# A change to a kernel

A Trainium2 kernel in Tile for eight cores. Each change is traced through the code before it is run; then its result is given, and at the end why.

## The inputs

From the reference program:

~~~python
D_MODEL = 1024
BATCH = 1
SEQ = 1024
DEPTH = 1
GRID_W = 64
CTX_LEN = 256
D_MIX = D_MODEL
D_SGU = D_MIX // 2
SGU_HEADS = 4
SGU_HEAD_DIM = D_SGU // SGU_HEADS
CHUNK = 128
D_LRU = D_MIX - D_SGU
LRU_HEADS = 8
LRU_HEAD_DIM = D_LRU // LRU_HEADS
CONV_W = 4
CONV_PAD = (1, 2)
RG_C = 8.0
N_EXPERTS = 16
EC_FACTOR = 2
D_EXPERT = 2048
N_MOD = 6
D_IN = 2 * D_SGU + 2 * D_LRU
EPS = 1e-6
kernel_name = "hybrid_sgu_rglru_ecmoe_dit"
_drawn_inputs = setup_float32
def setup_float32(seed: int = 0) -> dict:
    key = jax.random.key(0)
    ks = jax.random.split(key, 32)
    f32 = jnp.float32
    def nrm(k, shape, scale):
        return jax.random.normal(k, shape, f32) * scale
    a0 = jax.random.uniform(ks[20], (DEPTH, 2, D_LRU), f32, 0.9, 0.999)
    p = a0 ** (1.0 / RG_C)
    rg_lam = jnp.log(p) - jnp.log1p(-p)
    return {
        "x": nrm(ks[0], (BATCH, SEQ, D_MODEL), 1.0),
        "c": nrm(ks[1], (BATCH, D_MODEL), 1.0),
        "ctx": nrm(ks[2], (BATCH, CTX_LEN, D_MODEL), 1.0),
        "c_ctx": nrm(ks[3], (D_MODEL,), 1.0),
        "w_mod": nrm(ks[4], (DEPTH, D_MODEL, N_MOD * D_MODEL), 0.5 * D_MODEL ** -0.5),
        "b_mod": nrm(ks[5], (DEPTH, N_MOD * D_MODEL), 0.02),
        "norm1_g": 1.0 + nrm(ks[6], (DEPTH, D_MODEL), 0.02),
        "norm2_g": 1.0 + nrm(ks[7], (DEPTH, D_MODEL), 0.02),
        "w_in": nrm(ks[8], (DEPTH, D_MODEL, D_IN), D_MODEL ** -0.5),
        "sgu_g": 1.0 + nrm(ks[9], (DEPTH, D_SGU), 0.02),
        "sgu_w": nrm(ks[10], (DEPTH, SGU_HEADS, CHUNK, CHUNK), CHUNK ** -0.5),
        "sgu_b": 1.0 + nrm(ks[11], (DEPTH, SGU_HEADS, CHUNK), 0.02),
        "conv_w": nrm(ks[12], (DEPTH, CONV_W, D_LRU), CONV_W ** -0.5),
        "conv_b": nrm(ks[13], (DEPTH, D_LRU), 0.02),
        "rg_wa": nrm(ks[14], (DEPTH, 2, LRU_HEADS, LRU_HEAD_DIM, LRU_HEAD_DIM), LRU_HEAD_DIM ** -0.5),
        "rg_ba": nrm(ks[15], (DEPTH, 2, D_LRU), 0.02),
        "rg_wi": nrm(ks[16], (DEPTH, 2, LRU_HEADS, LRU_HEAD_DIM, LRU_HEAD_DIM), LRU_HEAD_DIM ** -0.5),
        "rg_bi": nrm(ks[17], (DEPTH, 2, D_LRU), 0.02),
        "rg_lam": rg_lam,
        "w_out": nrm(ks[18], (DEPTH, D_MIX, D_MODEL), D_MIX ** -0.5),
        "w_router": nrm(ks[19], (DEPTH, D_MODEL, N_EXPERTS), D_MODEL ** -0.5),
        "w1": nrm(ks[21], (DEPTH, N_EXPERTS, D_MODEL, D_EXPERT), D_MODEL ** -0.5),
        "w3": nrm(ks[22], (DEPTH, N_EXPERTS, D_MODEL, D_EXPERT), D_MODEL ** -0.5),
        "w2": nrm(ks[23], (DEPTH, N_EXPERTS, D_EXPERT, D_MODEL), D_EXPERT ** -0.5),
        "final_g": 1.0 + nrm(ks[24], (D_MODEL,), 0.02),
    }
def setup_float32(seed=0):
    import zlib
    import numpy as np
    out = dict(_drawn_inputs(seed))
    spreads = {}
    factors = {'norm1_g': 4.958,
     'norm2_g': 8.0,
     'sgu_g': 8.0,
     'sgu_b': 8.0,
     'rg_ba': 8.0,
     'rg_bi': 8.0,
     'final_g': 2.839}
    for name, (base, spread) in spreads.items():
        noise = np.random.default_rng([zlib.crc32(name.encode()), seed]).standard_normal(out[name].shape)
        drawn = base * np.exp(spread * noise) if base else spread * noise
        out[name] = __import__('jax').numpy.asarray(drawn.astype(out[name].dtype))
    for name, factor in factors.items():
        out[name] = (out[name] * factor).astype(out[name].dtype)
    return out
def setup_inputs():
    return {k: jnp.asarray(v).astype(jnp.bfloat16) for k, v in setup_float32(0).items()}
~~~

## The kernel

This version passes the check below.

~~~python
import ml_dtypes
import numpy as np
from concourse import bass, mybir
from concourse.replica_groups import get_cc_xor_peer_info
BF = mybir.dt.bfloat16
F32 = mybir.dt.float32
AF = mybir.ActivationFunctionType
ALU = mybir.AluOpType
AX = mybir.AxisListType
MESH = ("core_a", "core_b", "hbm")
RG = [list(range(8))]
EPS = 1e-6
NSLOT = 10
NLATE = 4
def input_shard_spec():
    return {
        "x": (None, MESH, None),
        "c": (None, MESH),
        "c_ctx": (MESH,),
        "w_mod": (None, MESH, None),
        "w1": (None, MESH, None, None),
        "w3": (None, MESH, None, None),
        "w2": (None, MESH, None, None),
    }
def _static_table():
    i = np.arange(128)
    ident = np.eye(128)
    iota = np.broadcast_to(i[None, :], (128, 128))
    later = -(i[None, :] <= i[:, None]).astype(np.float32)
    ones = np.ones((128, 128))
    return np.concatenate([ident, iota, later, ones], axis=1).astype(ml_dtypes.bfloat16)
def _core_table():
    t = np.zeros((8, 128, 68), np.float32)
    for r in range(8):
        t[r, :, 2 * r] = 1.0
        t[r, :, 16 + 2 * r + 1] = 1.0
        t[r, :, 32 + 7 + r] = 1.0
        t[r, :, 48 + 14 - r] = 1.0
        t[r, :, 64] = 0.0 if r == 0 else 1.0
        t[r, :, 65] = 0.0 if r == 7 else 1.0
    return t
def kernel(tc, ins, outs):
    nc = tc.nc
    out = outs[0]
    sync_dep = mybir.DependencyInfo(mybir.DependencyClass.Sync, mybir.DependencyReason.DATA)
    V, S, G, T = nc.vector, nc.scalar, nc.gpsimd, nc.tensor
    stat_d = nc.inline_tensor(_static_table(), name="stat_tab")
    core_d = nc.inline_tensor(_core_table(), name="core_tab")
    pid = nc.sync.partition_id()
    wpool_cm = tc.sbuf_pool(name="wts", bufs=1)
    wpool = wpool_cm.__enter__()
    cpool_cm = tc.sbuf_pool(name="keep", bufs=1)
    cp = cpool_cm.__enter__()
    ps_cm = tc.psum_pool(name="ps", bufs=6)
    pp = ps_cm.__enter__()
    def ps(shape=(128, 512), dt=F32):
        return pp.tile(list(shape), dt, name="ps", tag="ps", bufs=6)
    def acc(shape=(128, 512), dt=F32):
        return pp.tile(list(shape), dt, name="acc", tag="acc", bufs=2)
    def keep_warm(p, n, w=512):
        for _ in range(n):
            T.matmul(p[:, 0:w], lhsT=stat[:, 0:128], rhs=stat[:, 0:w], start=True, stop=True, skip_group_check=True)
    mix_cm = tc.sbuf_pool(name="mix", bufs=1)
    mp = mix_cm.__enter__()
    issued = []
    def wdma(o, i, q=nc.sync):
        d = q.dma_start(out=o, in_=i)
        if len(issued) >= 4:
            tc.add_manual_dep(d.ins, issued[-4].ins.name, sync_dep, reason="stream depth")
        issued.append(d)
    ms = tc.manual_schedule(engines={mybir.EngineType.PE, mybir.EngineType.Activation, mybir.EngineType.DVE, mybir.EngineType.Pool})
    ms.__enter__()
    t2 = dict(tag="t2", bufs=8)
    f5 = dict(tag="f5", bufs=6)
    hd = [slice(0, 4), slice(4, 8)]
    m1a = mp.tile([128, 8, 32], F32, name="m1a")
    m2a = mp.tile([128, 8, 32], F32, name="m2a")
    sall = mp.tile([128, 8, 32], F32, name="sall")
    h2a = cp.tile([128, 8, 1024], BF, name="h2a")
    ac = cp.tile([128, 8, 2], F32, name="ac")
    col = tc.collective(replica_groups=RG, shared_outs=[m1a[:], m2a[:], sall[:], h2a[:], ac[:]], sems=6)
    cc = col.__enter__()
    fg = cp.tile([128, 1024], BF, name="fg")
    eps_t = cp.tile([128, 2], F32, name="eps_t")
    V.memset(eps_t[:], EPS)
    half = cp.tile([128, 1], F32, name="half")
    V.memset(half[:], -0.5)
    ss = mp.tile([128, 2], F32, name="ss")
    V.memset(ss[:], 1.0)
    bd = mp.tile([128, 2, 8, 128], BF, name="bd")
    V.memset(bd[:], 0.0)
    AAH = mp.tile([128, 2, 8, 16], F32, name="AAH")
    Z = mp.tile([128, 8, 160], F32, name="Z")
    V.memset(Z[:], 0.0)
    Xp = mp.tile([128, 4, 169], BF, name="Xp")
    V.memset(Xp[:], 0.0)
    wm = mp.tile([128, 2048], BF, name="wm", tag="t4", bufs=1)
    warm = cp.tile([128, 2], F32, name="warm")
    S.activation(warm[:], eps_t[:], AF.Tanh)
    cc2 = mp.tile([128, 2], BF, name="cc2")
    nc.sync.dma_start(out=cc2[:, 0:1], in_=ins["c"].rearrange("o p -> p o"))
    nc.sync.dma_start(out=cc2[:, 1:2], in_=ins["c_ctx"].rearrange("(p o) -> p o", o=1))
    xt = mp.tile([128, 1024], BF, name="xt")
    nc.sync.dma_start(out=xt[:], in_=ins["x"][0])
    nc.sync.dma_start(out=wm[:], in_=ins["w_mod"][0, :, 0:2048])
    stat = cp.tile([128, 512], BF, name="stat")
    nc.gpsimd.dma_start(out=stat[:], in_=stat_d[:, :])
    vec = mp.tile([124, 128], BF, name="vec")
    row = 0
    rows = {}
    for nm, n in (("b_mod", 48), ("norm1_g", 8), ("rg_lam", 8), ("conv_w", 16), ("rg_ba", 8), ("rg_bi", 8),
                  ("conv_b", 4), ("norm2_g", 8), ("sgu_g", 4), ("final_g", 8), ("sgu_b", 4)):
        src = ins[nm][:] if len(ins[nm].shape) == 1 else ins[nm][0].flatten() if len(ins[nm].shape) > 2 else ins[nm][0]
        q = nc.gpsimd if row >= 80 else nc.scalar
        q.dma_start(out=vec[row:row + n, :], in_=src.rearrange("(n p) -> n p", p=128))
        rows[nm] = row
        row += n
    win = {}
    win_src = ins["w_in"][0].rearrange("(k p) f -> p k f", p=128)
    def load_win(c0):
        if c0 != 1024:
            win[c0] = wpool.tile([128, 8, 512], BF, name="wch", tag="wch", bufs=NSLOT)
        for k in range(4 if c0 == 1024 else 0, 8, 2):
            wdma(win[c0][:, k:k + 2, :], win_src[:, k:k + 2, c0:c0 + 512])
    win[1024] = wpool.tile([128, 8, 512], BF, name="wch", tag="wch", bufs=NSLOT)
    wdma(win[1024][:, 0:2, :], win_src[:, 0:2, 1024:1536])
    ct = mp.tile([35, 1024], BF, name="ct")
    ctx = ins["ctx"][0]
    nc.sync.dma_start(out=ct[1:33, :], in_=ctx[bass.ds(pid * 32, 32), :])
    nc.sync.dma_start(out=ct[0:1, :], in_=ctx[bass.ds((pid * 32 + 255) % 256, 1), :])
    nc.sync.dma_start(out=ct[33:35, :], in_=ctx[bass.ds((pid * 32 + 32) % 256, 2), :])
    ident = stat[:, 0:128]
    iota = stat[:, 128:256]
    later = stat[:, 256:384]
    onesb = stat[:, 384:512]
    wdma(win[1024][:, 2:4, :], win_src[:, 2:4, 1024:1536], nc.scalar)
    th = mp.tile([128, 2], F32, name="th")
    S.activation(th[:], cc2[:], AF.Tanh, scale=0.5)
    sil = mp.tile([128, 2], F32, name="sil")
    V.scalar_tensor_tensor(out=sil[:], in0=th[:], scalar=1.0, in1=cc2[:], op0=ALU.add, op1=ALU.mult)
    sil4 = mp.tile([128, 2, 2], BF, name="sil4")
    V.tensor_scalar(out=sil4[:, 0, :], in0=sil[:], scalar1=0.5, scalar2=None, op0=ALU.mult)
    V.scalar_tensor_tensor(out=sil4[:, 1, :], in0=sil[:], scalar=0.5, in1=sil4[:, 0, :], op0=ALU.mult, op1=ALU.subtract)
    junk = mp.tile([128, 1024], BF, name="junk", **t2)
    cn = mp.tile([35, 1024], BF, name="cn", **t2)
    xT = mp.tile([128, 8, 128], BF, name="xT", **t2)
    rs = mp.tile([128, 2], F32, name="rs")
    S.activation(junk[:], xt[:], AF.Square, accum_out=ss[:, 0:1])
    S.activation(warm[:, 0:1], eps_t[:, 0:1], AF.Softplus)
    V.tensor_scalar(out=ss[:, 0:1], in0=ss[:, 0:1], scalar1=1.0 / 1024, scalar2=EPS, op0=ALU.mult, op1=ALU.add)
    G.tensor_tensor(out=rs[:, 0:1], in0=ss[:, 0:1], in1=half[:], op=ALU.pow)
    S.activation(junk[0:35, :], ct[:], AF.Square, accum_out=ss[0:35, 1:2])
    load_win(1024)
    ctab = cp.tile([128, 68], F32, name="ctab")
    nc.sync.dma_start(out=ctab[:], in_=core_d[bass.ds(pid, 1), :, :].rearrange("o p f -> p (o f)"))
    m1ps = ps((128, 16, 2, 2))
    for b in range(16):
        T.matmul(m1ps[:, b], lhsT=wm[:, 128 * b:128 * b + 128], rhs=sil4[:].rearrange("p a b -> p (a b)"), start=True, stop=True)
    m1 = mp.tile([128, 16, 2], F32, name="m1")
    def bcast(dst, src, k):
        cc.remote_dma_broadcast_einops(dst, src, remote_sem=cc.sems[k], repeat="R p f -> S p R f")
        cc.wait_inc(cc.sems[k], 16, acquire=[dst])
    identf = cp.tile([128, 128], F32, name="identf")
    G.tensor_copy(identf[:], ident)
    dg = mp.tile([128, 2, 128], BF, name="dg")
    V.tensor_scalar(out=dg[:, 0, :], in0=ident, scalar1=rs[:, 0:1], scalar2=None, op0=ALU.mult)
    V.scalar_tensor_tensor(out=dg[:, 1, :], in0=ident, scalar=rs[:, 0:1], in1=dg[:, 0, :], op0=ALU.mult, op1=ALU.subtract)
    V.tensor_copy(m1[:], m1ps[:, :, 0, :])
    m1_done = V.tensor_tensor(out=m1[:], in0=m1[:], in1=m1ps[:, :, 1, :], op=ALU.add)
    bcast(m1a[:], m1[:].rearrange("p a b -> p (a b)"), 0)
    first = True
    for gi, nm in enumerate(("rg_wa", "rg_wi")):
        for par in range(2):
            src = ins[nm][0].rearrange("d (j two) i o -> two i (d j) o", two=2)[par]
            dd = nc.sync.dma_start(out=bd[64 * par:64 * par + 64, gi, :, 64 * par:64 * par + 64], in_=src)
            if first:
                tc.add_manual_dep(dd.ins, m1_done.ins.name, sync_dep, reason="exchange first")
            first = False
    wm2 = wpool.tile([128, 4096], BF, name="wch", tag="wch", bufs=NSLOT)
    for k in range(4):
        wdma(wm2[:, 1024 * k:1024 * k + 1024], ins["w_mod"][0, :, 2048 + 1024 * k:3072 + 1024 * k])
    load_win(512)
    sw = mp.tile([128, 4, 128], BF, name="sw")
    nc.sync.dma_start(out=sw[:], in_=ins["sgu_w"][0].rearrange("h p q -> p h q"))
    load_win(1536)
    load_win(0)
    wr = mp.tile([128, 8, 16], BF, name="wr")
    nc.sync.dma_start(out=wr[:], in_=ins["w_router"][0].rearrange("(k p) e -> p k e", p=128))
    wout = [wpool.tile([128, 4, 1024], BF, name="wch", tag="wch", bufs=NSLOT) for _ in range(2)]
    wout_src = ins["w_out"][0].rearrange("(k p) f -> p k f", p=128)
    for k in range(8):
        wdma(wout[k // 4][:, k % 4, :], wout_src[:, k, :])
    order = []
    for e in range(2):
        order += [(nm, e, g) for g in range(4) for nm in ("w1", "w3")] + [("w2", e, g) for g in range(4)]
    chunks = {}
    def load_chunk(key, pool, tag, bufs):
        nm, e, g = key
        src = ins[nm][0, e].rearrange("(k p) f -> p k f", p=128)
        if nm == "w2":
            t = pool.tile([128, 4, 1024], BF, name=tag, tag=tag, bufs=bufs)
            for k in range(4):
                wdma(t[:, k, :], src[:, 4 * g + k, :])
        else:
            t = pool.tile([128, 8, 512], BF, name=tag, tag=tag, bufs=bufs)
            for k in range(0, 8, 2):
                wdma(t[:, k:k + 2, :], src[:, k:k + 2, 512 * g:512 * g + 512])
        chunks[key] = t
    vps = ps((128, 124), BF)
    T.transpose(vps[:], vec[:], ident[0:124, 0:124])
    cv = cp.tile([128, 124], F32, name="cv")
    V.tensor_copy(cv[:], vps[:])
    def vcol(nm, i, n=1):
        return cv[:, rows[nm] + i:rows[nm] + i + n]
    pxs = [ps((128, n, 128)) for n in (4, 3, 1)]
    px = [pxs[0][:, b] for b in range(4)] + [pxs[1][:, b] for b in range(3)] + [pxs[2][:, 0]]
    pc = ps((128, 8, 36), BF)
    for b in range(8):
        for q in range(2):
            T.matmul(px[b], lhsT=xt[:, 128 * b:128 * b + 128], rhs=dg[:, q, :], start=q == 0, stop=q == 1)
    V.tensor_scalar(out=ss[:, 1:2], in0=ss[:, 1:2], scalar1=1.0 / 1024, scalar2=EPS, op0=ALU.mult, op1=ALU.add)
    G.tensor_tensor(out=rs[:, 1:2], in0=ss[:, 1:2], in1=half[:], op=ALU.pow)
    kk = mp.tile([128, 8], F32, name="kk")
    S.activation(kk[:], vcol("rg_lam", 0, 8), AF.Softplus, scale=-1.0)
    S.activation(warm[:, 0:1], kk[:, 0:1], AF.Tanh)
    cwd = mp.tile([128, 16, 128], BF, name="cwd", tag="c4", bufs=1)
    for i in range(8, 16):
        G.tensor_scalar(out=cwd[:, i, :], in0=ident, scalar1=vcol("conv_w", i), scalar2=None, op0=ALU.mult)
    V.tensor_scalar(out=cn[:], in0=ct[:], scalar1=rs[0:35, 1:2], scalar2=None, op0=ALU.mult)
    wp = ps()
    keep_warm(wp, 3)
    for b in range(8):
        T.transpose(pc[:, b, 0:35], cn[:, 128 * b:128 * b + 128], ident[0:35, 0:35])
    psb = ps((128, 4, 128))
    for h in range(4):
        T.transpose(psb[:, h], vcol("sgu_b", h).to_broadcast([128, 128]), identf[:])
    keep_warm(wp, 4)
    msum = mp.tile([128, 16, 2], F32, name="msum")
    V.tensor_reduce(out=msum[:].rearrange("p a b -> p (a b)"), in_=m1a[:].rearrange("p r c -> p c r"), axis=AX.X, op=ALU.add)
    V.tensor_tensor(out=msum[:], in0=msum[:], in1=vcol("b_mod", 0, 16).unsqueeze(2).to_broadcast([128, 16, 2]), op=ALU.add)
    g1s = mp.tile([128, 8, 2], F32, name="g1s")
    V.scalar_tensor_tensor(out=g1s[:], in0=msum[:, 8:16, :], scalar=1.0, in1=vcol("norm1_g", 0, 8).unsqueeze(2).to_broadcast([128, 8, 2]), op0=ALU.add, op1=ALU.mult)
    hT = mp.tile([128, 8, 163], BF, name="hT")
    hc = mp.tile([128, 8, 35], F32, name="hc", **t2)
    V.tensor_tensor(out=hc[:], in0=pc[:, :, 0:35], in1=g1s[:, :, 1:2].to_broadcast([128, 8, 35]), op=ALU.mult)
    V.tensor_tensor(out=hT[:, :, 128:163], in0=hc[:], in1=msum[:, 0:8, 1:2].to_broadcast([128, 8, 35]), op=ALU.add)
    V.tensor_scalar(out=hT[:, :, 128:129], in0=hT[:, :, 128:129], scalar1=ctab[:, 64:65], scalar2=None, op0=ALU.mult)
    V.tensor_scalar(out=hT[:, :, 161:163], in0=hT[:, :, 161:163], scalar1=ctab[:, 65:66], scalar2=None, op0=ALU.mult)
    for b in (0, 1, 2, 3, 7):
        S.activation(hT[:, b, 0:128], px[b], AF.Identity, bias=msum[:, b, 0:1], scale=g1s[:, b, 0:1])
    for b in (4, 5, 6):
        V.tensor_scalar(out=hT[:, b, 0:128], in0=px[b], scalar1=g1s[:, b, 0:1], scalar2=msum[:, b, 0:1], op0=ALU.mult, op1=ALU.add)
    sb_b = mp.tile([128, 512], BF, name="sb_b")
    S.copy(sb_b[:], psb[:].rearrange("p a b -> p (a b)"))
    def taps(js):
        for j in js:
            for i in (j, 4 + j):
                V.tensor_scalar(out=cwd[:, i, :], in0=ident, scalar1=vcol("conv_w", i), scalar2=None, op0=ALU.mult)
    taps([0])
    V.tensor_scalar(out=kk[:], in0=kk[:], scalar1=-4.0, scalar2=None, op0=ALU.mult)
    C = mp.tile([128, 4, 160], F32, name="C")
    Cb = mp.tile([128, 4, 160], BF, name="Cb")
    def proj(j):
        p = ps((128, 163))
        for k in range(8):
            T.matmul(p[:], lhsT=win[1024][:, k, 128 * j:128 * j + 128], rhs=hT[:, k, :], start=k == 0, stop=k == 7)
        xv = Xp[:, j, 0:134].rearrange("p (a b) -> p a b", a=2)[:, :, 1:65]
        if j % 2:
            S.copy(xv, p[:, 0:128].rearrange("p (a b) -> p a b", a=2))
            S.copy(Xp[:, j, 134:169], p[:, 128:163])
        else:
            V.tensor_copy(xv, p[:, 0:128].rearrange("p (a b) -> p a b", a=2))
            V.tensor_copy(Xp[:, j, 134:169], p[:, 128:163])
    def conv(j):
        p = ps((128, 168))
        for w in range(4):
            T.matmul(p[:, 0:166], lhsT=cwd[:, 4 * w + j, :], rhs=Xp[:, j, w:w + 166], start=w == 0, stop=w == 3)
        cx, pv = C[:, j, 0:128].rearrange("p (a b) -> p a b", a=2), p[:, 0:134].rearrange("p (a b) -> p a b", a=2)[:, :, 0:64]
        if j % 2:
            V.tensor_scalar(out=cx, in0=pv, scalar1=vcol("conv_b", j), scalar2=None, op0=ALU.add)
            V.tensor_scalar(out=C[:, j, 128:160], in0=p[:, 134:166], scalar1=vcol("conv_b", j), scalar2=None, op0=ALU.add)
        else:
            S.activation(cx, pv, AF.Identity, bias=vcol("conv_b", j))
            S.activation(C[:, j, 128:160], p[:, 134:166], AF.Identity, bias=vcol("conv_b", j))
        V.tensor_copy(Cb[:, j], C[:, j])
    proj(0)
    taps([1, 2, 3])
    proj(1)
    conv(0)
    proj(2)
    conv(1)
    proj(3)
    conv(2)
    conv(3)
    thr = mp.tile([128, 8, 160], F32, name="thr", **f5)
    thi = mp.tile([128, 8, 160], F32, name="thi", **f5)
    def gate_mm(gi, d, dst):
        for h in range(2):
            p = ps((128, 2, 160))
            for jj in range(2):
                j = 2 * h + jj
                dj = 4 * d + j
                b = rows["rg_ba"] + 8 * gi + dj
                T.matmul(p[:, jj], lhsT=vec[:], rhs=ident[0:124, b:b + 1].to_broadcast([124, 160]), start=jj == 0, stop=False, skip_group_check=True)
                T.matmul(p[:, jj], lhsT=bd[:, gi, dj, :], rhs=Cb[:, j, :], start=False, stop=True, skip_group_check=True)
            S.activation(dst[:, 4 * d + 2 * h:4 * d + 2 * h + 2], p[:], AF.Tanh, scale=0.5)
    Y = mp.tile([128, 8, 160], F32, name="Y", **f5)
    A = mp.tile([128, 8, 160], F32, name="A", **f5)
    tt = mp.tile([128, 8, 160], F32, name="tt", **f5)
    A2 = mp.tile([128, 8, 160], F32, name="A2", **f5)
    CH = mp.tile([128, 2, 8, 160], F32, name="CH")
    smry = mp.tile([128, 2, 2, 8], F32, name="smry")
    def fl(t, d):
        v = t[:, 4 * d:4 * d + 4, :].rearrange("p j t -> p (j t)")
        return v if d == 0 else v[:, ::-1]
    def step_y(d):
        V.scalar_tensor_tensor(out=Y[:, hd[d]], in0=thr[:, hd[d]], scalar=1.0, in1=kk[:, hd[d]].unsqueeze(2).to_broadcast([128, 4, 160]), op0=ALU.add, op1=ALU.mult)
    gate_mm(0, 0, thr)
    step_y(0)
    gate_mm(0, 1, thr)
    step_y(1)
    p2 = ps((128, 32, 2))
    for b in range(32):
        T.matmul(p2[:, b], lhsT=wm2[:, 128 * b:128 * b + 128], rhs=sil4[:, :, 0], start=True, stop=True)
    m2 = mp.tile([128, 32], F32, name="m2")
    V.tensor_copy(m2[:], p2[:, :, 0])
    V.tensor_tensor(out=m2[:], in0=m2[:], in1=p2[:, :, 1], op=ALU.add)
    bcast(m2a[:], m2[:], 2)
    def product(d):
        V.tensor_tensor_scan(out=fl(CH[:, 0], d), data0=fl(A, d), data1=fl(Z, d), initial=0.0, op0=ALU.mult, op1=ALU.add)
    for d in range(2):
        S.activation(A[:, hd[d]], Y[:, hd[d]], AF.Exp)
        S.activation(A2[:, hd[d]], Y[:, hd[d]], AF.Exp, scale=2.0)
        S.activation(tt[:, hd[d]], Y[:, hd[d]], AF.Tanh, scale=-1.0)
        cl = (slice(0, 129, 128), slice(127, 160, 32))[d]
        G.tensor_copy(Z[:, hd[d], cl], A[:, hd[d], cl])
        G.memset(A[:, hd[d], cl], 0.0)
    for d in range(2):
        product(d)
        V.scalar_tensor_tensor(out=A2[:, hd[d]], in0=A2[:, hd[d]], scalar=1.0, in1=tt[:, hd[d]], op0=ALU.add, op1=ALU.mult)
    for d in range(2):
        gate_mm(1, d, thi)
        V.scalar_tensor_tensor(out=thi[:, hd[d]], in0=thi[:, hd[d]], scalar=1.0, in1=C[:], op0=ALU.add, op1=ALU.mult)
    for d in range(2):
        S.activation(tt[:, hd[d]], A2[:, hd[d]], AF.Sqrt)
    vp = acc()
    for k in range(8):
        T.matmul(vp[:], lhsT=hT[:, k, 0:128], rhs=win[512][:, k, :], start=k == 0, stop=k == 7)
    gxp = acc((128, 4, 128))
    for j in range(4):
        for k in range(8):
            T.matmul(gxp[:, j], lhsT=win[1536][:, k, 128 * j:128 * j + 128], rhs=hT[:, k, 0:128], start=k == 0, stop=k == 7)
    gup = ps((128, 4, 128))
    for j in range(4):
        for k in range(8):
            T.matmul(gup[:, j], lhsT=win[0][:, k, 128 * j:128 * j + 128], rhs=hT[:, k, 0:128], start=k == 0, stop=k == 7)
    for d in range(2):
        V.scalar_tensor_tensor(out=thi[:, hd[d]], in0=thi[:, hd[d]], scalar=0.5, in1=tt[:, hd[d]], op0=ALU.mult, op1=ALU.mult)
        V.tensor_tensor_scan(out=fl(CH[:, 1], d), data0=fl(A, d), data1=fl(thi, d), initial=0.0, op0=ALU.mult, op1=ALU.add)
    md = cp.tile([128, 32], F32, name="md")
    wrg = mp.tile([128, 8, 16], F32, name="wrg")
    m2t = wrg[:].rearrange("p (a b) e -> p a (b e)", a=4)
    G.tensor_tensor(out=m2t, in0=m2a[:, 0:4], in1=m2a[:, 4:8], op=ALU.add)
    G.tensor_tensor(out=m2t[:, 0:2], in0=m2t[:, 0:2], in1=m2t[:, 2:4], op=ALU.add)
    G.tensor_tensor(out=m2t[:, 0], in0=m2t[:, 0], in1=m2t[:, 1], op=ALU.add)
    G.tensor_tensor(out=md[:], in0=m2t[:, 0], in1=vcol("b_mod", 16, 32), op=ALU.add)
    G2 = cp.tile([128, 8], F32, name="G2")
    G.tensor_tensor(out=G2[:], in0=md[:, 16:24], in1=vcol("norm2_g", 0, 8), op=ALU.mult)
    G.tensor_tensor(out=G2[:], in0=G2[:], in1=vcol("norm2_g", 0, 8), op=ALU.add)
    wrf = mp.tile([128, 8, 16], F32, name="wrf")
    G.tensor_copy(wrf[:], wr[:])
    G.tensor_tensor(out=wrg[:], in0=wrf[:], in1=G2[:].unsqueeze(2).to_broadcast([128, 8, 16]), op=ALU.mult)
    plc = ps((128, 16))
    for b in range(8):
        T.matmul(plc[:], lhsT=md[:, 8 + b:9 + b].to_broadcast([128, 128]), rhs=wrf[:, b], start=b == 0, stop=b == 7)
    lc = mp.tile([128, 16], F32, name="lc")
    pg = [ps((128, 4, 128)) for _ in range(2)]
    for hb in range(2):
        for b in range(4):
            T.transpose(pg[hb][:, b], md[:, 24 + 4 * hb + b:25 + 4 * hb + b].to_broadcast([128, 128]), identf[:])
    gv = mp.tile([128, 512], F32, name="gv", **t2)
    gv2 = mp.tile([128, 512], F32, name="gv2", **t2)
    gxT = mp.tile([128, 4, 128], F32, name="gxT", **t2)
    guT = mp.tile([128, 4, 128], F32, name="guT", **t2)
    vss = mp.tile([128, 4], F32, name="vss")
    vrs = mp.tile([128, 4], F32, name="vrs")
    mixT = mp.tile([128, 8, 128], BF, name="mixT")
    GC = mp.tile([128, 8, 128], F32, name="GC", tag="t4", bufs=1)
    swT = mp.tile([128, 4, 128], BF, name="swT")
    vn = mp.tile([128, 4, 128], BF, name="vn")
    sT = mp.tile([128, 4, 128], F32, name="sT", **t2)
    G0 = mp.tile([128, 4, 128], F32, name="G0", **t2)
    G0b = mp.tile([128, 4, 128], BF, name="G0b", **t2)
    g2r = cp.tile([128, 1024], F32, name="g2r")
    S.activation(gv[:], vp[:], AF.Gelu_apprx_tanh)
    S.activation(gxT[:], gxp[:], AF.Gelu_apprx_tanh)
    S.activation(guT[:], gup[:], AF.Gelu_apprx_tanh)
    for h in range(4):
        S.activation(gv2[:, 128 * h:128 * h + 128], gv[:, 128 * h:128 * h + 128], AF.Square, accum_out=vss[:, h:h + 1])
    G.tensor_tensor(out=GC[:, hd[0]], in0=CH[:, 0, hd[0], 0:128], in1=gxT[:], op=ALU.mult)
    G.tensor_scalar(out=vss[:], in0=vss[:], scalar1=1.0 / 128, scalar2=EPS, op0=ALU.mult, op1=ALU.add)
    G.tensor_tensor(out=vrs[:], in0=vss[:], in1=half[:].to_broadcast([128, 4]), op=ALU.pow)
    for d in range(2):
        for q, cl in enumerate(((159, 127), (128, 0))[d]):
            V.tensor_copy(smry[:, :, q, hd[d]], CH[:, :, hd[d], cl])
    bcast(sall[:], smry[:].rearrange("p a q b -> p (a q b)"), 1)
    G.tensor_tensor(out=GC[:, hd[1]], in0=CH[:, 0, hd[1], 0:128], in1=gxT[:], op=ALU.mult)
    S.copy(lc[:], plc[:])
    pw = ps((128, 4, 128), BF)
    for h in range(4):
        T.transpose(pw[:, h], sw[:, h], ident)
    S.copy(swT[:], pw[:])
    pxT = ps((128, 8, 128), BF)
    for b in range(8):
        T.transpose(pxT[:, b], xt[:, 128 * b:128 * b + 128], ident)
    for hb in range(2):
        S.copy(g2r[:, 512 * hb:512 * hb + 512], pg[hb][:].rearrange("p a b -> p (a b)"))
    S.copy(xT[:], pxT[:])
    S.activation(warm[:, 1:2], xT[:, 0, 0:1], AF.Exp, scale=0.0)
    V.tensor_tensor(out=G0[:], in0=CH[:, 1, 0:4, 0:128], in1=CH[:, 1, 4:8, 0:128], op=ALU.add)
    V.tensor_tensor(out=G0b[:], in0=G0[:], in1=gxT[:], op=ALU.mult)
    V.tensor_tensor(out=vn[:], in0=gv[:].rearrange("p (h c) -> p h c", h=4), in1=vrs[:].unsqueeze(2).to_broadcast([128, 4, 128]), op=ALU.mult)
    keep_warm(ps(), 4)
    yps = [acc((128, 4, 128)) for _ in range(2)]
    def out_proj(w, k, rhs, first=False, last=False):
        for b in range(8):
            T.matmul(yps[b // 4][:, b % 4], lhsT=w[:, k, 128 * b:128 * b + 128], rhs=rhs, start=first and b % 4 == 0, stop=last, skip_group_check=True)
    out_proj(wout[1], 0, G0b[:, 0], first=True)
    sp_ = ps((128, 4, 128))
    for h in range(4):
        T.matmul(sp_[:, h], lhsT=vn[:, h], rhs=swT[:, h], start=True, stop=True)
    for k in range(1, 4):
        out_proj(wout[1], k, G0b[:, k])
    for h in range(4):
        V.scalar_tensor_tensor(out=sT[:, h], in0=sp_[:, h], scalar=vcol("sgu_g", h), in1=sb_b[:, 128 * h:128 * h + 128], op0=ALU.mult, op1=ALU.add)
        if h % 2:
            G.tensor_tensor(out=mixT[:, h - 1:h + 1], in0=sT[:, h - 1:h + 1], in1=guT[:, h - 1:h + 1], op=ALU.mult)
    for k in range(4):
        out_proj(wout[0], k, mixT[:, k])
    sv = sall[:].rearrange("p r (h q dj) -> p r h q dj", h=2, q=2)
    for ah in range(2):
        for d in range(2):
            src = sv[:, :, ah, :, 4 * d:4 * d + 4]
            if d:
                src = src[:, ::-1]
            V.tensor_copy(AAH[:, ah, 4 * d:4 * d + 4, :].rearrange("p j (q r) -> p j q r", q=2), src.rearrange("p r q j -> p j q r"))
        if ah == 0:
            V.memset(AAH[:, 0, :, 0:1], 0.0)
    stt_ = mp.tile([128, 8, 16], F32, name="stt_")
    V.tensor_tensor_scan(out=stt_[:].rearrange("p a b -> p (a b)"), data0=AAH[:, 0].rearrange("p a b -> p (a b)"), data1=AAH[:, 1].rearrange("p a b -> p (a b)"), initial=0.0, op0=ALU.mult, op1=ALU.add)
    V.tensor_tensor(out=stt_[:].rearrange("p (d j) s -> p d j s", d=2), in0=stt_[:].rearrange("p (d j) s -> p d j s", d=2), in1=ctab[:, 32:64].rearrange("p (d s) -> p d s", d=2).unsqueeze(2).to_broadcast([128, 2, 4, 16]), op=ALU.mult)
    carry = mp.tile([128, 8], F32, name="carry")
    V.tensor_reduce(out=carry[:], in_=stt_[:], axis=AX.X, op=ALU.add)
    lt = mp.tile([128, 4, 128], F32, name="lt", tag="c4", bufs=1)
    for j in range(4):
        S.activation(lt[:, j], GC[:, j], AF.Copy, scale=carry[:, j:j + 1])
        V.scalar_tensor_tensor(out=mixT[:, 4 + j], in0=GC[:, 4 + j], scalar=carry[:, 4 + j:5 + j], in1=lt[:, j], op0=ALU.mult, op1=ALU.add)
    x1T = mp.tile([128, 8, 128], F32, name="x1T", **f5)
    sq = mp.tile([128, 8, 128], BF, name="sq", **t2)
    for k in range(4):
        out_proj(wout[1], k, mixT[:, 4 + k], last=k == 3)
    sp2 = ps((128, 1))
    lg = ps((128, 16))
    for b in (4, 5):
        S.activation(x1T[:, b], yps[1][:, b - 4], AF.Copy, scale=md[:, b:b + 1])
        G.tensor_tensor(out=x1T[:, b], in0=x1T[:, b], in1=xT[:, b], op=ALU.add)
    border = (0, 1, 2, 3, 6, 7, 4, 5)
    for b in (0, 1, 2, 3, 6, 7):
        V.scalar_tensor_tensor(out=x1T[:, b], in0=yps[b // 4][:, b % 4], scalar=md[:, b:b + 1], in1=xT[:, b], op0=ALU.mult, op1=ALU.add)
    for b in border:
        if b > 5:
            V.tensor_tensor(out=sq[:, b], in0=x1T[:, b], in1=x1T[:, b], op=ALU.mult)
        else:
            S.activation(sq[:, b], x1T[:, b], AF.Square)
        T.matmul(lg[:], lhsT=x1T[:, b], rhs=wrg[:, b], start=b == 0, stop=b == 5)
    for b in range(8):
        T.matmul(sp2[:], lhsT=sq[:, b], rhs=onesb[:, 0:1], start=b == 0, stop=b == 7)
    s2 = mp.tile([128, 1], F32, name="s2")
    V.tensor_scalar(out=s2[:], in0=sp2[:], scalar1=1.0 / 1024, scalar2=EPS, op0=ALU.mult, op1=ALU.add)
    r2 = mp.tile([128, 1], F32, name="r2")
    G.tensor_tensor(out=r2[:], in0=s2[:], in1=half[:], op=ALU.pow)
    lgs = mp.tile([128, 16], F32, name="lgs")
    V.scalar_tensor_tensor(out=lgs[:], in0=lg[:], scalar=r2[:], in1=lc[:], op0=ALU.mult, op1=ALU.add)
    mx = mp.tile([128, 1], F32, name="mx")
    V.tensor_reduce(out=mx[:], in_=lgs[:], axis=AX.X, op=ALU.max, negate=True)
    ex = mp.tile([128, 16], F32, name="ex")
    sm = mp.tile([128, 1], F32, name="sm")
    S.activation(ex[:], lgs[:], AF.Exp, bias=mx[:], accum_out=sm[:])
    V.reciprocal(sm[:], sm[:])
    aff = mp.tile([128, 8, 2], F32, name="aff")
    V.tensor_scalar(out=aff[:].rearrange("p r e -> p (r e)"), in0=ex[:], scalar1=sm[:], scalar2=None, op0=ALU.mult)
    cc.remote_dma_broadcast_einops(ac[:], aff[:], remote_sem=cc.sems[3], rearrange="R p S f -> S p R f")
    cc.wait_inc(cc.sems[3], 16, acquire=[ac[:]])
    h2 = mp.tile([128, 2, 512], BF, name="h2", **t2)
    x1 = cp.tile([128, 2, 512], F32, name="x1")
    pr = [ps((128, 4, 128)) for _ in range(2)]
    for hb in range(2):
        for b in range(4):
            T.transpose(pr[hb][:, b], x1T[:, 4 * hb + b], identf[:])
        S.activation(h2[:, hb], pr[hb][:].rearrange("p a b -> p (a b)"), AF.Copy, scale=r2[:])
        bcast(h2a[:, :, 512 * hb:512 * hb + 512], h2[:, hb], 4 + hb)
    col.__exit__(None, None, None)
    for hb in range(2):
        V.tensor_copy(x1[:, hb], pr[hb][:].rearrange("p a b -> p (a b)"))
    for key in order[:NSLOT]:
        load_chunk(key, wpool, "wch", NSLOT)
    mix_cm.__exit__(None, None, None)
    late_cm = tc.sbuf_pool(name="late", bufs=1, reuse_waits="tile")
    lp = late_cm.__enter__()
    for key in order[NSLOT:NSLOT + NLATE]:
        load_chunk(key, lp, "wl", NLATE)
    for key in order[NSLOT + NLATE:20]:
        load_chunk(key, wpool, "wch", NSLOT)
    recv = [wpool.tile([128, 8, 512], BF, name="wch", tag="wch", bufs=NSLOT) for _ in range(2)]
    for key in order[20:]:
        load_chunk(key, lp, "wl", NLATE)
    P = lp.tile([128, 2, 8, 128], BF, name="P")
    PT = lp.tile([128, 2, 8, 128], BF, name="PT")
    hid = {e: lp.tile([128, 16, 128], BF, name=f"hid{e}") for e in range(2)}
    xe = {e: lp.tile([128, 8, 128], BF, name=f"xe{e}") for e in range(2)}
    ye = {e: lp.tile([128, 1024], BF, name=f"ye{e}") for e in range(2)}
    achl = lp.tile([128, 8, 2, 2], BF, name="achl")
    V.tensor_copy(achl[:, :, :, 0], ac[:])
    V.tensor_tensor(out=achl[:, :, :, 1], in0=ac[:], in1=achl[:, :, :, 0], op=ALU.subtract)
    rowb = lp.tile([128, 2, 1024], F32, name="rowb", tag="rb", bufs=1)
    pe_rows = {}
    def rows_of(e):
        pe_rows[e] = [ps((128, 4, 128)) for _ in range(2)]
        for hb in (1, 0):
            for b in range(4):
                T.transpose(pe_rows[e][hb][:, b], ac[:, 4 * hb + b, e:e + 1].to_broadcast([128, 128]), identf[:])
    def rows_out(e):
        for hb in (1, 0):
            o = rowb[:, e, 512 * hb:512 * hb + 512]
            p = pe_rows[e][hb][:].rearrange("p a b -> p (a b)")
            if hb and e == 0:
                V.tensor_copy(o, p)
            else:
                S.copy(o, p)
    rank = lp.tile([128, 8, 2], F32, name="rank")
    rankx = lp.tile([128, 8, 2], F32, name="rankx")
    jk = lp.tile([128, 1024], BF, name="jk")
    gate = lp.tile([128, 2], F32, name="gate")
    rp = {}
    cmps = {}
    jv = lp.tile([128, 128], BF, name="jv")
    behind = lp.tile([128, 2, 8], F32, name="behind")
    V.memset(behind[:], 0.0)
    def compare(e, ks):
        for k in ks:
            a = ac[:, k, e:e + 1]
            cmp_ = lp.tile([128, 1024], BF, name="cmp", tag="cmp", bufs=5)
            m = 128 * k + 128
            tie = lp.tile([128, 128], BF, name="tie", tag="tie", bufs=6)
            V.tensor_scalar(out=cmp_[:, m - 128:1024], in0=rowb[:, e, m - 128:1024], scalar1=a, scalar2=None, op0=ALU.is_le)
            if k < 3:
                G.tensor_scalar(out=tie[:], in0=rowb[:, e, m - 128:m], scalar1=a, scalar2=None, op0=ALU.is_equal)
                G.tensor_tensor(out=tie[:], in0=tie[:], in1=later, op=ALU.mult)
            else:
                V.scalar_tensor_tensor(out=tie[:], in0=rowb[:, e, m - 128:m], scalar=a, in1=later, op0=ALU.is_equal, op1=ALU.mult)
            if k < 6:
                S.activation(jk[:, m:1024], cmp_[:, m:1024], AF.Copy, scale=-1.0, bias=1.0, accum_out=behind[:, e, k:k + 1])
            elif k < 7:
                V.tensor_scalar(out=jv[:], in0=rowb[:, e, m:1024], scalar1=a, scalar2=None, op0=ALU.is_gt, op1=ALU.add, accum_out=behind[:, e, k:k + 1])
            cmps[e, k] = cmp_, tie
    def count(e, ks):
        if e not in rp:
            rp[e] = acc((128, 8))
        for k in ks:
            cmp_, tie = cmps[e, k]
            for i in range(k, 8):
                T.matmul(rp[e][:, i:i + 1], lhsT=cmp_[:, 128 * i:128 * i + 128], rhs=onesb[:, 0:1], start=k == 4 and i == 4, stop=False, skip_group_check=True)
            T.matmul(rp[e][:, k:k + 1], lhsT=tie[:], rhs=onesb[:, 0:1], start=False, stop=k == 7, skip_group_check=True)
    ahead = lp.tile([128, 8], F32, name="ahead")
    ties = lp.tile([128, 8], F32, name="ties")
    def rank_rows(e, ks):
        for k in ks:
            a = ac[:, k, e:e + 1]
            cmp_ = lp.tile([128, 1024], BF, name="cmp", tag="cmp", bufs=5)
            m = 128 * k
            if k:
                V.tensor_scalar(out=cmp_[:, 0:m], in0=rowb[:, e, 0:m], scalar1=a, scalar2=None, op0=ALU.is_ge)
            V.tensor_scalar(out=cmp_[:, m:1024], in0=rowb[:, e, m:1024], scalar1=a, scalar2=None, op0=ALU.is_gt)
            S.activation(jk[:], cmp_[:], AF.Copy, accum_out=ahead[:, k:k + 1])
            tie = lp.tile([128, 128], BF, name="tie", tag="tie", bufs=6)
            V.scalar_tensor_tensor(out=tie[:], in0=rowb[:, e, m:m + 128], scalar=a, in1=later, op0=ALU.is_equal, op1=ALU.mult, accum_out=ties[:, k:k + 1])
    def select(e):
        if e == 0:
            V.tensor_tensor(out=rank[:, :, e], in0=rp[e][:], in1=behind[:, e], op=ALU.add)
        else:
            V.scalar_tensor_tensor(out=rank[:, :, e], in0=ahead[:], scalar=-1.0, in1=ties[:], op0=ALU.add, op1=ALU.subtract)
        for i in range(8):
            V.tensor_scalar(out=P[:, e, i], in0=iota, scalar1=rank[:, i, e:e + 1], scalar2=None, op0=ALU.is_equal)
    def gather(e):
        p = gp[e]
        for ds, is_ in ((range(4), range(4)), (range(4), range(4, 8)), (range(4, 8), range(8))):
            for d in ds:
                pd = p[d % 4][:, d // 4]
                for i in is_:
                    T.matmul(pd, lhsT=h2a[:, i, 128 * d:128 * d + 128], rhs=P[:, e, i], start=i == 0 and d < 4, stop=i == 7, skip_group_check=True)
                if 7 not in is_:
                    continue
                if d % 2:
                    V.tensor_scalar(out=xe[e][:, d], in0=pd, scalar1=G2[:, d:d + 1], scalar2=md[:, 8 + d:9 + d], op0=ALU.mult, op1=ALU.add)
                else:
                    S.activation(xe[e][:, d], pd, AF.Identity, scale=G2[:, d:d + 1], bias=md[:, 8 + d:9 + d])
    def gates(e):
        p = ps((128, 2))
        for i in range(8):
            T.matmul(p[:], lhsT=P[:, e, i], rhs=achl[:, i, e], start=i == 0, stop=i == 7)
        V.tensor_reduce(out=gate[:, e:e + 1], in_=p[:], axis=AX.X, op=ALU.add)
    def select_rows(e):
        for r in range(8):
            V.tensor_scalar(out=P[:, e, r], in0=iota, scalar1=rankx[:, r, e:e + 1], scalar2=None, op0=ALU.is_equal)
    def turn_rows(e):
        p = ps((128, 8, 128), BF)
        for r in range(8):
            T.transpose(p[:, r], P[:, e, r], ident)
        S.copy(PT[:, e], p[:])
    def ffn13(e, g):
        p1 = ps((128, 4, 128))
        p3 = ps((128, 4, 128))
        for pt, nm in ((p1, "w1"), (p3, "w3")):
            w = chunks[nm, e, g]
            for f in range(4):
                for k in range(8):
                    T.matmul(pt[:, f], lhsT=w[:, k, 128 * f:128 * f + 128], rhs=xe[e][:, k], start=k == 0, stop=k == 7)
        sg = lp.tile([128, 4, 128], F32, name="sg", tag="sg", bufs=2)
        S.activation(sg[:], p1[:], AF.Silu)
        V.tensor_tensor(out=hid[e][:, 4 * g:4 * g + 4], in0=sg[:], in1=p3[:], op=ALU.mult)
    def ffn2(e, cols):
        yp = [ps((128, c1 - c0)) for c0, c1 in cols]
        for g in range(4):
            w = chunks["w2", e, g]
            for t, (c0, c1) in zip(yp, cols):
                for k in range(4):
                    T.matmul(t[:], lhsT=hid[e][:, 4 * g + k], rhs=w[:, k, c0:c1], start=g == 0 and k == 0, stop=g == 3 and k == 3)
        for t, (c0, c1) in zip(yp, cols):
            V.scalar_tensor_tensor(out=ye[e][:, c0:c1], in0=t[:], scalar=gate[:, e:e + 1], in1=g2r[:, c0:c1], op0=ALU.mult, op1=ALU.mult)
    def send(e, c0, c1, dst, sem):
        c2.remote_dma_broadcast_einops(dst, ye[e][:, c0:c1], remote_sem=c2.sems[sem], repeat="R p f -> S p R f")
        c2.wait_inc(c2.sems[sem], 16, acquire=[dst])
    def place(e, src, c0, c1, start=False, stop=False):
        t = tot[c0 // 512][:, c0 % 512:c0 % 512 + c1 - c0]
        for r in range(8):
            T.matmul(t, lhsT=PT[:, e, r], rhs=src[:, r], start=start and r == 0, stop=stop and r == 7, skip_group_check=True)
    for hb in range(2):
        p = ps((128, 4, 128))
        for b in range(4):
            T.transpose(p[:, b], vcol("final_g", 4 * hb + b).to_broadcast([128, 128]), identf[:])
        S.copy(fg[:, 512 * hb:512 * hb + 512], p[:].rearrange("p a b -> p (a b)"))
    keep_warm(ps(), 4)
    rows_of(0)
    rows_out(0)
    rows_of(1)
    gp = {0: [ps((128, 2, 128)) for _ in range(4)]}
    for k in (4, 0, 1, 2, 3, 5, 6, 7):
        compare(0, [k])
        count(0, [k])
        keep_warm(gp[0][3][:].rearrange("p a b -> p (a b)"), 2, 256)
    select(0)
    rows_out(1)
    gather(0)
    rank_rows(1, [0, 1, 2])
    ffn13(0, 0)
    gates(0)
    rank_rows(1, [3, 4, 5])
    ffn13(0, 1)
    rank_rows(1, [6, 7])
    ffn13(0, 2)
    select(1)
    ffn13(0, 3)
    gp[1] = [ps((128, 2, 128)) for _ in range(4)]
    gather(1)
    gates(1)
    ffn2(0, [(0, 512), (512, 1024)])
    ob = lp.tile([128, 2, 512], BF, name="ob")
    xah = lp.tile([128, 2, 512], BF, name="xah")
    xal = lp.tile([128, 2, 512], BF, name="xal")
    xg = lp.tile([128, 1024], F32, name="xg")
    fin = lp.tile([128, 8, 512], BF, name="fin", tag="rb", bufs=1)
    G.memset(fin[:], 0.0)
    rows_in = [recv[0], fin]
    pieces = [(0, 512), (512, 768), (768, 1024)]
    with tc.collective(replica_groups=RG, shared_outs=[rankx[:], recv[0][:], recv[1][:], fin[:], h2a[:]], sems=15) as c2:
        c2.remote_dma_broadcast_einops(rankx[:], rank[:], remote_sem=c2.sems[14], rearrange="R p S f -> S p R f")
        c2.wait_inc(c2.sems[14], 16, acquire=[rankx[:]])
        send(0, 0, 512, recv[0][:], 0)
        ffn13(1, 0)
        for hb in range(2):
            S.copy(xah[:, hb], x1[:, hb])
            V.tensor_tensor(out=xal[:, hb], in0=x1[:, hb], in1=xah[:, hb], op=ALU.subtract)
        select_rows(0)
        select_rows(1)
        ffn13(1, 1)
        turn_rows(0)
        turn_rows(1)
        tot = [acc() for _ in range(2)]
        ffn13(1, 2)
        place(0, recv[0][:], 0, 512, start=True)
        hold = lp.tile([128, 1], F32, name="hold")
        hh = G.memset(hold[:], 0.0)
        tc.add_manual_dep(hh.ins, issued[-4].ins.name, sync_dep, reason="weights first")
        send(0, 512, 1024, recv[1][:], 1)
        ffn13(1, 3)
        ffn2(1, pieces)
        for q, (c0, c1) in enumerate(pieces):
            send(1, c0, c1, h2a[:, :, c0:c1], 2 + q)
        fs = lp.tile([128, 4], F32, name="fs")
        V.memset(fs[:, 3:4], EPS)
        f1 = lp.tile([128, 1], F32, name="f1")
        for hb in range(2):
            T.matmul(tot[hb][:], lhsT=ident, rhs=xah[:, hb], start=hb == 1, stop=False, skip_group_check=True)
            T.matmul(tot[hb][:], lhsT=ident, rhs=xal[:, hb], start=False, stop=False, skip_group_check=True)
        place(0, recv[1][:], 512, 1024)
        for q, (c0, c1) in enumerate(pieces):
            place(1, h2a[:, :, c0:c1], c0, c1, stop=True)
            t = tot[c0 // 512][:, c0 % 512:c0 % 512 + c1 - c0]
            S.activation(jk[:, c0:c1], t, AF.Square, scale=1.0 / 32, accum_out=fs[:, q:q + 1])
            if q == 2:
                V.tensor_reduce(out=f1[:], in_=fs[:], axis=AX.X, op=ALU.add)
            V.tensor_tensor(out=xg[:, c0:c1], in0=t, in1=fg[:, c0:c1], op=ALU.mult)
        f2 = lp.tile([128, 1], F32, name="f2")
        G.tensor_tensor(out=f2[:], in0=f1[:], in1=half[:], op=ALU.pow)
        obf = ob[:].rearrange("p a b -> p (a b)")
        for hb in range(2):
            V.tensor_scalar(out=ob[:, hb, 0:288], in0=xg[:, 512 * hb:512 * hb + 288], scalar1=f2[:], scalar2=None, op0=ALU.mult)
            S.activation(ob[:, hb, 288:512], xg[:, 512 * hb + 288:512 * hb + 512], AF.Copy, scale=f2[:])
        ov = out[0].rearrange("(r p) d -> p r d", p=128)
        nc.sync.dma_start(out=ov[:, 0, :], in_=obf)
        for arm in tc.SwitchCoreId([mybir.EngineType.Pool], n=128):
            r = arm.logical % 8
            peers = [get_cc_xor_peer_info(arm.logical - r + q, q, node_id_4=arm.node_id_4) for q in range(8)]
            for hb in range(2 if r else 0):
                c2.remote_dma(rows_in[hb][:, r], ob[:, hb], remote_sem=c2.sems[6 + 4 * hb + r // 2], pid=peers[r].peer_pid, routing_id=peers[r].peer_routing_id, dma_engine_mask=peers[r].peer_dma_mask)
            if r == 0:
                for hb in range(2):
                    for q in range(4):
                        n = sum(peers[z].peer_dma_mask.bit_count() for z in (2 * q, 2 * q + 1) if z)
                        c2.wait_inc(c2.sems[6 + 4 * hb + q], n, acquire=[rows_in[hb][:, max(1, 2 * q):2 * q + 2]])
    ms.__exit__(None, None, None)
    for hb in range(2):
        for q in range(4):
            (nc.sync if q % 2 else nc.scalar).dma_start(out=ov[:, max(1, 2 * q):2 * q + 2, 512 * hb:512 * hb + 512], in_=rows_in[hb][:, max(1, 2 * q):2 * q + 2])
    late_cm.__exit__(None, None, None)
    ps_cm.__exit__(None, None, None)
    cpool_cm.__exit__(None, None, None)
    wpool_cm.__exit__(None, None, None)
~~~

## The check

Each version is built for the chip and then run in the instruction-level simulator with its race detector on. The run must end, and the outputs must be finite and agree with the reference within bounds. A version can fail by a data race, a semaphore race, a deadlock, NaN or inf, wrong values, a read of memory that it has not written, or a refusal by the build. The simulator fills memory that was never written with NaN and refuses most reads of bytes that still belong to an earlier tile. Tile gives a tile its slot at its first write; tiles of one tag take their slots in the order in which the code first writes them, while other ready work may be reordered; a deadlock over slots is found when the kernel is built.

## Change 1, to the kernel above

~~~diff
--- before.py
+++ after.py
@@ -511,7 +511,7 @@
         load_chunk(key, lp, "wl", NLATE)
     for key in order[NSLOT + NLATE:20]:
         load_chunk(key, wpool, "wch", NSLOT)
-    recv = [wpool.tile([128, 8, 512], BF, name="wch", tag="wch", bufs=NSLOT) for _ in range(2)]
+    recv = [wpool.tile([128, 8, 512], BF, name="wch", tag="wch", bufs=NSLOT) for _ in range(3)]
     for key in order[20:]:
         load_chunk(key, lp, "wl", NLATE)
     P = lp.tile([128, 2, 8, 128], BF, name="P")
@@ -632,8 +632,8 @@
         yp = [ps((128, c1 - c0)) for c0, c1 in cols]
         for g in range(4):
             w = chunks["w2", e, g]
-            for t, (c0, c1) in zip(yp, cols):
-                for k in range(4):
+            for k in range(4):
+                for t, (c0, c1) in zip(yp, cols):
                     T.matmul(t[:], lhsT=hid[e][:, 4 * g + k], rhs=w[:, k, c0:c1], start=g == 0 and k == 0, stop=g == 3 and k == 3)
         for t, (c0, c1) in zip(yp, cols):
             V.scalar_tensor_tensor(out=ye[e][:, c0:c1], in0=t[:], scalar=gate[:, e:e + 1], in1=g2r[:, c0:c1], op0=ALU.mult, op1=ALU.mult)
@@ -680,9 +680,9 @@
     xg = lp.tile([128, 1024], F32, name="xg")
     fin = lp.tile([128, 8, 512], BF, name="fin", tag="rb", bufs=1)
     G.memset(fin[:], 0.0)
-    rows_in = [recv[0], fin]
+    rows_in = [recv[2], fin]
     pieces = [(0, 512), (512, 768), (768, 1024)]
-    with tc.collective(replica_groups=RG, shared_outs=[rankx[:], recv[0][:], recv[1][:], fin[:], h2a[:]], sems=15) as c2:
+    with tc.collective(replica_groups=RG, shared_outs=[rankx[:], recv[0][:], recv[1][:], recv[2][:], fin[:], h2a[:]], sems=15) as c2:
         c2.remote_dma_broadcast_einops(rankx[:], rank[:], remote_sem=c2.sems[14], rearrange="R p S f -> S p R f")
         c2.wait_inc(c2.sems[14], 16, acquire=[rankx[:]])
         send(0, 0, 512, recv[0][:], 0)
@@ -697,7 +697,6 @@
         turn_rows(1)
         tot = [acc() for _ in range(2)]
         ffn13(1, 2)
-        place(0, recv[0][:], 0, 512, start=True)
         hold = lp.tile([128, 1], F32, name="hold")
         hh = G.memset(hold[:], 0.0)
         tc.add_manual_dep(hh.ins, issued[-4].ins.name, sync_dep, reason="weights first")
@@ -710,8 +709,9 @@
         V.memset(fs[:, 3:4], EPS)
         f1 = lp.tile([128, 1], F32, name="f1")
         for hb in range(2):
-            T.matmul(tot[hb][:], lhsT=ident, rhs=xah[:, hb], start=hb == 1, stop=False, skip_group_check=True)
+            T.matmul(tot[hb][:], lhsT=ident, rhs=xah[:, hb], start=True, stop=False, skip_group_check=True)
             T.matmul(tot[hb][:], lhsT=ident, rhs=xal[:, hb], start=False, stop=False, skip_group_check=True)
+        place(0, recv[0][:], 0, 512)
         place(0, recv[1][:], 512, 1024)
         for q, (c0, c1) in enumerate(pieces):
             place(1, h2a[:, :, c0:c1], c0, c1, stop=True)
~~~

### Trace

1. The diff, in its order.
 - `recv` grows from two tiles to three, tag `wch`, `bufs=NSLOT` (10), shape [128, 8, 512] BF.
 - `ffn2` swaps its two inner loops, so `k` is outside and the column pieces `t` inside; PSUM tag `ps`.
 - `rows_in` becomes `[recv[2], fin]`; before, its first entry was `recv[0]`.
 - `shared_outs` of `c2` gains `recv[2][:]`; `sems=15` stays.
 - `place(0, recv[0][:], 0, 512, start=True)` after `ffn13(1, 2)` is removed.
 - The `xah` matmul takes `start=True` for both halves, and `place(0, recv[0][:], 0, 512)` without start follows the loop; PSUM tag `acc`.

2. Slots of `wch`. The first writes are win[1024], wm2, win[512], win[1536], win[0], wout[0], wout[1] in slots 0 to 6. `order[0..9]` then takes 7, 8, 9, 0, 1, 2, 3, 4, 5, 6. `order[14..19]` takes 7, 8, 9, 0, 1, 2, replacing `order[0..5]`. recv[0] takes slot 3 (held `order[6]`, w1 e0 g3), recv[1] slot 4 (`order[7]`, w3 e0 g3), and recv[2] slot 5, which held `order[8]`, that is `("w2", 0, 0)`. The pool stays at ten slots, so no bytes are added.

3. Can the wait for slot 5 close a cycle? Its last reader is `ffn2(0, [(0, 512), (512, 1024)])`, in the code before `with tc.collective(...)`. That call needs `hid[0]`, `gate[:, 0:1]`, `g2r` and w2 chunks `order[8..11]`, and none of these comes from `c2`. `order[20..23]` in `wl` replaces `order[10..13]`: the first two also wait for `ffn2(0)`, the last two for `ffn13(1, 0)`. `ffn13(1, 0)` reads `xe[1]` and `order[12]`, `order[13]`, which do not depend on `recv`. The `hold` memset waits on `issued[-4]`, a load of `order[23]`, reachable by the same chain. No cycle is seen.

4. The loop swap in `ffn2`. Does a start in one piece wipe another's sum? `yp = [ps((128, c1 - c0)) ...]` gives each piece its own `ps` tile, padded to a bank. For g=0, k=0 each piece starts in its own bank. At g=1, k=2 each adds `hid[e][:, 6]` times its columns. At g=3, k=3 each stops. The Trainium skill's PSUM page says a first matmul clears bits over its whole bank in the quadrants written, and only that bank. With three pieces there are three banks of six. Each piece still receives 16 matmuls in the same k order, so the suspicion closes.

5. The accumulation in `tot`. Previously tot[0] was started by `place` and `hb == 1` started only tot[1]. Now tot[0] gets xah with start=True, then xal, then eight matmuls of `PT[:, 0, r]` on recv[0][:, r], then eight from `h2a[:, :, 0:512]` with stop at r=7. tot[1] gets xah with start=True, xal, recv[1], then the pieces 512:768 and 768:1024 at columns 0:256 and 256:512. `start=start and r == 0` is False in every `place` call left, so no bit is cleared after the ident matmuls. One start per bank comes first and covers all 512 columns on 128 partitions. The sums are complete.

6. Does the later read of recv[0] meet another write? Its one writer is `send(0, 0, 512, recv[0][:], 0)`, acquired by `wait_inc(c2.sems[0], 16, ...)`. The final row transfers used to land in recv[0], and now land in recv[2], so they cannot overtake the moved `place`. recv[1] is unchanged. The semaphores `6 + 4 * hb + r // 2` keep indices 6 to 13, with the same counts.

7. Who writes recv[2] before it is read? The lines naming it are `shared_outs`, `rows_in[hb][:, r]` in `c2.remote_dma(...)`, the acquire under `if r == 0`, and the last loop's `in_=rows_in[hb][:, max(1, 2 * q):2 * q + 2]`. The remote_dma targets row r on one peer, `peers[r]`. Its loop `for q in range(8)` builds the id `arm.logical - r + q` with xor distance q, so for q = r the peer is the one that differs by r from a core of rank r, which is rank 0. Only core 0 waits for arrivals.
 - Core 0: rows 1 to 7 each come from one core; row 0 is neither sent nor read, since `max(1, 0)` is 1. All bytes read are written and acquired.
 - Core 3: it sends `ob` to row 3 of core 0, but nothing arrives in its own recv[2]. No memset names recv[2], and no `send` has it as destination.
 - Core 7: likewise, its own recv[2] gets nothing.

8. Do cores 1 to 7 read it? The final loop stands after `ms.__exit__` and outside `SwitchCoreId`, so every core executes `dma_start(out=ov[:, ...], in_=rows_in[hb][:, ...])`. For hb=0, q=0 the source is recv[2][:, 1:2]; for q=1 rows 2:4; for q=3 rows 6:8. Before the change those bytes on cores 1 to 7 held the data that `send(0, 0, 512, recv[0][:], 0)` broadcast into all eight rows. The hb=1 half reads `fin`, which has `G.memset(fin[:], 0.0)`; recv[2] has no such line.

9. Does `shared_outs` count as a write? `fin` is also listed there and is still cleared by a memset; every other listed tile is filled by a broadcast from all cores. The printed lines show no fill by the listing itself. On cores 1 to 7, slot 5 still holds the `("w2", 0, 0)` weights, bytes of an earlier tile.

10. Weighing. The slot turnover, loop swap and PSUM start all close. What remains is the store on cores 1 to 7 from recv[2], certain on every schedule as no local or remote write reaches it there. The forecast is a refused read of bytes that belong to an earlier tile, at the first output store from `rows_in[0]`. NaN, race and wrong values rank below it; the slot had been written with finite weights.

Verdict before the run: it reads memory that it has not written, or goes out of bounds (chance of passing: 8 in 100).

### Result

The version read memory that it had not written, or went out of bounds.

~~~text
concourse.bass_interp.WorkerFailure: Worker process crashed during simulation: 2 (exit code 1), 3 (exit code 1), 4 (exit code 1), 5 (exit code 1), 6 (exit code 1), 7 (exit code 1), 8 (exit code 1)
Worker 2 raised RuntimeError: Attempt to read data for sbuf tensor wch_1007 (id: 120) accessed memory that's potentially conflicting with
- wch_941 (line 201, id: 106)
(The other workers' errors are in this exception's `raised`, and on stderr.)
~~~

## Trying a fix

Steps 7 to 10 found this fault. Workers 2 to 8 match cores 1 to 7; `wch_1007` is `recv[2]`, stored unwritten there, and `wch_941` is an earlier weight tile whose bytes remain. A local clear before `c2` opens, as `fin` has, can supply the write.

~~~diff
--- before.py
+++ after.py
@@ -681,4 +681,5 @@
     fin = lp.tile([128, 8, 512], BF, name="fin", tag="rb", bufs=1)
     G.memset(fin[:], 0.0)
+    G.memset(recv[2][:], 0.0)
     rows_in = [recv[2], fin]
     pieces = [(0, 512), (512, 768), (768, 1024)]
~~~

The clear writes all eight rows on every core, so the last stores read owned bytes. It stands before `c2`, as the clear of `fin` does, so arrivals should follow it. `recv[2]` is now written first of the three and moves to slot 3, with `recv[0]` and `recv[1]` in slots 4 and 5. Their last readers, `ffn13(0, 3)` and `ffn2(0)`, need nothing from `c2`. A fault hidden in the moved sums remains a small risk. Chance of passing: 88 in 100.

The patched version passed the check.

The pass confirms that the clear removes the refused read and that the other hunks pass with it; the patched version was not run on a chip. It cures the fault by a real write on every core. It gives up some freedom: Pool's clear must wait for `ffn13(0, 3)` to release slot 3. Storing `rows_in` on core 0 alone would be another place. That workers 2 to 8 are cores 1 to 7 is likely, not printed.

## Why change 1 failed

The check decides the case: it refuses most reads of bytes that still belong to an earlier tile, and a `dma_start` source as here is among them. Before the change, `send(0, 0, 512, recv[0][:], 0)` filled all eight rows of the stored tile on every core. A chip would likely be unharmed (not run): ranks 1 to 7 would store stale finite weights where the passing kernel already stores broadcast pieces and zeros, and rank 0's rows arrive and are awaited.

The trace in hindsight. The forecast was right. Steps 7 and 8 decided it. Recounted: seven tiles precede `order`, so `order[8]` falls in slot 5 and `order[14..19]` take over the slots of `order[0..5]`; that leaves slots 3, 4 and 5 for the three `recv` tiles. Semaphores 6 to 13 and 16 matmuls per piece also hold. The result settles the doubt in step 9: listing a tile in `shared_outs` does not count as filling it. The patched version keeps every hunk and passes, which bears out steps 4 to 6 in the simulator, and step 3 with `recv[2]` first written in slot 3 and the other two in 4 and 5.

To carry over. When a receive buffer is split off from one that a broadcast also filled, check on each core, not only the receiving one, who writes the new tile before code outside the core arms reads it.
